# A change to a kernel

A Trainium2 kernel in raw Bass. Each change is traced through the code before it is run; then its result is given, and at the end why.

## The inputs

From the reference program:

~~~python
D_MODEL = 1024
BATCH = 1
SEQ = 128
DEPTH = 2
DEC_BATCH = 1
DEC_SEQ = 512
PAST_LEN = 128
GRID_W = 64
N_MIXERS = 2
N_ATTN_LAYERS = (DEPTH + N_MIXERS - 1) // N_MIXERS
N_SSD_LAYERS = DEPTH // N_MIXERS
N_HEADS = 16
N_KV_HEADS = 4
HEAD_DIM = D_MODEL // N_HEADS
KV_REP = N_HEADS // N_KV_HEADS
ROPE_THETA = 10000.0
Q_BLOCK = 128
SSD_EXPAND = 2
D_INNER = SSD_EXPAND * D_MODEL
SSD_HEAD_DIM = 64
SSD_HEADS = D_INNER // SSD_HEAD_DIM
SSD_GROUPS = 4
SSD_REP = SSD_HEADS // SSD_GROUPS
D_STATE = 128
D_CONV = 5
CHUNK = 128
CONV_DIM = D_INNER + 2 * SSD_GROUPS * D_STATE
IN_PROJ_DIM = D_INNER + CONV_DIM + 2 * SSD_HEADS
N_EXPERTS = 16
N_EXPERT_GROUPS = 4
EXPERTS_PER_GROUP = N_EXPERTS // N_EXPERT_GROUPS
TOP_K = 2
D_FF_EXPERT = D_MODEL // 4
EPS = 1e-6
kernel_name = "hybrid_gqa_ssd_moe_diffusion_step"
F32 = jnp.float32
~~~

The reference program's inputs, by name, type and shape:

~~~text
x_prompt: float32 [1, 128, 1024]
x_sample: float32 [1, 512, 1024]
c: float32 [1, 1024]
c_ctx: float32 [1024]
cache_k: float32 [1, 1, 128, 4, 64]
cache_v: float32 [1, 1, 128, 4, 64]
state_ssm: float32 [1, 1, 2, 32, 64, 128]
mod_w: float32 [2, 1024, 6144]
mod_b: float32 [2, 6144]
norm1_g: float32 [2, 1024]
norm2_g: float32 [2, 1024]
attn_w_qkv: float32 [1, 1024, 1536]
attn_q_norm_g: float32 [1, 64]
attn_k_norm_g: float32 [1, 64]
attn_w_o: float32 [1, 1024, 1024]
ssd_in_proj: float32 [1, 1024, 5184]
ssd_conv_w: float32 [1, 5, 3072]
ssd_conv_b: float32 [1, 3072]
ssd_dt_bias: float32 [1, 2, 32]
ssd_a_log: float32 [1, 2, 32]
ssd_d: float32 [1, 32]
ssd_norm_g: float32 [1, 2048]
ssd_out_proj: float32 [1, 2048, 1024]
router_w: float32 [1024, 16]
router_b: float32 [16]
expert_w_gate: float32 [2, 16, 1024, 256]
expert_w_up: float32 [2, 16, 1024, 256]
expert_w_down: float32 [2, 16, 256, 1024]
~~~

## The kernel

This version passes the check below. Parts that the changes do not touch are left out, as marked.

~~~python
import math
import numpy as np
import concourse.bass as bass
from concourse import mybir
from contextlib import ExitStack
F32 = mybir.dt.float32
I32 = mybir.dt.int32
U32 = mybir.dt.uint32
ALU = mybir.AluOpType
ACT = mybir.ActivationFunctionType
AX = mybir.AxisListType
P = 128
D = 1024
KD = D // P
# ... lines 15 to 27 left out
MAXT = (2 * TOK - NE) // P + NE + 1
MAXT += MAXT % 2
PG = 1024
# ... lines 31 to 37 left out
def tables():
    t = np.zeros((P, T_END), np.float32)
    r, c = np.arange(P)[:, None], np.arange(P)[None, :]
    for at, m in ((T_ID, r == c), (T_UP, r <= c), (T_LOW, r >= c), (T_GT, r > c), (T_LT, r < c), (T_ONE, r >= 0)):
        t[:, at:at + P] = m
# ... lines 43 to 63 left out
def backbone(nc, x_prompt, x_sample, c, c_ctx, cache_k, cache_v, state_ssm, mod_w, mod_b, norm1_g, norm2_g,
# ... lines 65 to 67 left out
    mod_d = nc.dram_tensor("mod_rows", (2, 2, 2, 3, D), F32, kind="Internal").ap()
    ctx = ExitStack()
    with ctx:
# ... lines 71 to 74 left out
        def sems(name, n):
            return [sem(f"{name}{i}") for i in range(n)]
        mem = sb("mem", [P, 50 * PG])
        tab = sb("tab", [P, T_END])
        ps = ctx.enter_context(nc.psum_tensor("ps", [P, 8, 512], F32))
        psf = ps[:, :, :].rearrange("p b n -> p (b n)")
        def page(at, n, parts=P):
            a = int(at * PG)
            return mem[0:parts, a:a + n]
        ident = tab[:, T_ID:T_ID + P]
        X = page(0, NT * D).rearrange("p (t n) -> p t n", t=NT)
        HT = page(5, KD * TOK).rearrange("p (k n) -> p k n", k=KD)
        WS = [page(10 + 4 * i, 4 * PG).rearrange("p (k n) -> p k n", k=KD) for i in range(3)]
        MB_ROWS = 3 * KD
        ROWS0 = page(33, P)
        COLS0 = page(33.125, P)
        bias_cols = COLS0[:, 2 * KD:2 * KD + 4 * MB_ROWS]
        g1_cols = COLS0[:, 2 * KD + 4 * MB_ROWS:].rearrange("p (l k) -> p l k", l=2)
        MODC = page(33.25, 8 * MB_ROWS).rearrange("p (c b) -> p c b", c=2)
# ... lines 94 to 99 stand in the diff
        CUM = small[:, :].rearrange("p (t d h) -> p t d h", t=NT, d=2)
        H = page(34, NT * D).rearrange("p (t n) -> p t n", t=NT)
        SQX = H[:, NT - 1, :]
        JUNK, G = page(39, D), page(40, D)
        ssq = sb("ssq", [P, 8])
        V = page(34, 6 * 256).rearrange("p (t n) -> p t n", t=6)
        QN = page(35.5, QK)
        SQ = page(36.75, QK)
        T2 = page(38, QK)
        QF = page(39.25, D)
        KDUP = page(40.25, 512).rearrange("p (g two d) -> p g two d", g=NKV, two=2)
        KDC = page(49, 512).rearrange("p (g two d) -> p g two d", g=NKV, two=2)
# ... lines 112 to 120 left out
        KBD = [page(at, 2 * P) for at in (25.75, 33.75, 35.5, 35.75)]
        PT = [page(at, 10 * 512).rearrange("p (a j n) -> p a j n", a=2, j=5) for at in (28, 36)]
# ... lines 123 to 154 left out
        def cut(at, *shape):
            v = route[:, at:at + math.prod(shape)]
# ... lines 157 to 202 left out
        WX = WS[0]
        WBC = page(14, 2048).rearrange("p (k n) -> p k n", k=KD)
        WDT = page(33, 512).rearrange("p (k n) -> p k n", k=KD)
        CWR = page(28, 3072, 6)
        DTB, AROW = page(32, 64), page(32, 128)[:, 64:128]
        sp0, sp1, sp2, sp3, sp4 = (page(28, 5 * 320)[:, 320 * i:320 * (i + 1)].rearrange("p (t d h) -> p t d h", t=NT, d=2)
                                   for i in range(5))
        CROWS = page(30.5, 3 * P)
        ZS = [page(33 + 0.5 * i, 512) for i in range(2)]
        ssy = sb("ssy", [P, NT, 4])
        ry = sb("ry", [P, NT])
        YT = [HT, page(44, KD * TOK).rearrange("p (k n) -> p k n", k=KD)]
        OM = [page(i, 512) for i in (42, 49)]
        WO = [[page(22, 4096).rearrange("p (k n) -> p k n", k=KD), WS[0]], [WS[2], WS[1]]]
        s_init, s_x = sem("s_init"), sem("s_x")
# ... lines 218 to 223 stand in the diff
        s_modst = sems("s_modst", 2)
        s_mb = sems("s_mb", 4)
        o_dve, o_act, o_pool = sem("o_dve"), sem("o_act"), sem("o_pool")
        s_amod = sem("s_amod")
        s_ss, s_var, s_sd = sem("s_ss"), sem("s_var"), sem("s_sd")
        s_hm, s_h, s_ht, s_hT = sem("s_hm"), sem("s_h"), sem("s_ht"), sem("s_hT")
        s_gqk, s_kv = sem("s_gqk"), sem("s_kv")
        s_qkv, s_sq, s_v, s_varq, s_sdq, s_qn, s_qg, s_t2, s_qf, s_tq, s_tqe = (
            sem(n) for n in "s_qkv s_sq s_v s_varq s_sdq s_qn s_qg s_t2 s_qf s_tq s_tqe".split())
        s_S, s_Sc, s_max, s_exp, s_T, s_ptd, s_pta, s_pv, s_oev, s_rx, s_rs, s_kz, s_Scc = (
            sem(n) for n in "s_S s_Sc s_max s_exp s_T s_ptd s_pta s_pv s_oev s_rx s_rs s_kz s_Scc".split())
        s_op, s_opm, s_x1 = (sem(n) for n in "s_op s_opm s_x1".split())
# ... lines 236 to 242 left out
        s_fso = sems("s_fso", 2)
        s_sub = sems("s_sub", 2)
        s_cst = sem("s_cst")
        s_cq = sems("s_cq", 2)
# ... lines 247 to 252 left out
        def moe_sems():
            names = "logit score sel pos slot sc xt xtc gu silu act at atc dn ycopy np all".split()
            m = {n: sem(f"s_e_{n}") for n in names}
            for n in "lgu ldn lxg yst gat".split():
                m[n] = sems(f"s_e_{n}", 2)
# ... lines 258 to 260 left out
        LED = {"pe": s_wused + [s_ip, s_yd, s_z, ES["dn"]],
               "act": [s_zs, s_yq, ES["xtc"], ES["ycopy"]] + s_fso + ES["yst"],
               "dve": [s_mcols, s_y, s_cbm, s_M, s_yz],
               "pool": [s_D]}
        MINP = 2 * TOK // P // 2
        block = ctx.enter_context(nc.Block())
        @block.sync
        def _(sp):
            sp.dma_start(tab[:, :], consts).then_inc(s_init, 16)
            sp.dma_start(ROWS0[0:KD, :], c_ctx.rearrange("(k p) -> k p", p=P)).then_inc(s_init, 16)
            sp.dma_start(ROWS0[KD:2 * KD, :], c[0, :].rearrange("(k p) -> k p", p=P)).then_inc(s_init, 16)
            sp.dma_start(ROWS0[2 * KD:2 * KD + 4 * MB_ROWS, :], mod_b.rearrange("l (b p) -> (l b) p", p=P)).then_inc(s_init, 16)
            sp.dma_start(ROWS0[2 * KD + 4 * MB_ROWS:P, :], norm1_g.rearrange("l (k p) -> (l k) p", p=P)).then_inc(s_init, 16)
# ... lines 274 to 288 stand in the diff
                for a in range(2):
                    for b in range(2):
                        sp.dma_start(WS[j][64 * a:64 * a + 64, 4 * b:4 * b + 4, :], wov[j, a, b]).then_inc(s_w[j], 16)
            load_wo(1)
# ... lines 293 to 301 stand in the diff
                         zeros.unsqueeze(1).to_broadcast([P, MAXT * 4, 256])).then_inc(s_clear, 16)
            sp.dma_start(RW[:, :, :], router_w.rearrange("(k p) e -> p k e", p=P)).then_inc(s_rw, 16)
            sp.dma_start(RB[:, :], router_b.partition_broadcast(P)).then_inc(s_rw, 16)
            def expert_loads(l):
                sp.wait_ge(ES["np"], l + 1)
                done = 0 if l == 0 else sp.value_load(npi[0:1, 0:1], min_val=MINP - 1, max_val=MAXT // 2 - 1) + 1
                trips = sp.value_load(npi[0:1, l:l + 1], min_val=MINP - 1, max_val=MAXT // 2 - 1)
                if l == 0:
                    sp.wait_ge(s_op, NT)
                gv = w_gate[l].rearrange("e (k p) f -> e p k f", p=P)
                uv = w_up[l].rearrange("e (k p) f -> e p k f", p=P)
# ... lines 313 to 319 left out
                def load_in(e, j):
                    sp.dma_start(WS[j][:, :, 0:FF], gv[e]).then_inc(ES["lgu"][j], 16)
                    sp.dma_start(WS[j][:, :, FF:2 * FF], uv[e]).then_inc(ES["lgu"][j], 16)
# ... lines 323 to 325 left out
                if l == 1:
                    sp.wait_ge(ES["dn"], done * 2 + 1)
# ... lines 328 to 333 left out
                with sp.Fori(0, trips) as i:
                    turn = i + done
# ... lines 336 to 350 left out
                sp.wait_ge(ES["dn"], (trips + done) * 2 + 1)
# ... lines 352 to 371 left out
            with sp.Fori(0, SG) as g:
# ... lines 373 to 393 left out
            sp.dma_start(WO[0][1], ov[0, 1]).then_inc(s_w[0], 16)
            sp.wait_ge(s_yo, 4 * SG)
            sp.dma_start(WO[1][0], ov[1, 0]).then_inc(s_w[2], 16)
# ... lines 397 to 399 left out
            sp.dma_start(WO[1][1], ov[1, 1]).then_inc(s_w[1], 16)
            sp.wait_ge(s_op2, 2 * NT)
            expert_loads(1)
        @block.tensor
        def _(pe):
            for s in LED["pe"]:
                pe.sem_inc(s, 1)
            def norm_transposes(nn):
                for t in range(NT):
                    n = nn * NT + t
                    pe.wait_ge(s_h, n + 1)
                    if n >= 2:
                        pe.wait_ge(s_hT, n - 1)
                    for k in range(KD):
# ... lines 414 to 447 stand in the diff
                    pe.wait_ge(s_kv, 48)
                    src = [KDC[:, :, :, :].rearrange("p g two d -> p (g two d)")]
                else:
                    pe.wait_ge(s_qf, t + 1)
                for r, s in enumerate(src):
# ... lines 453 to 476 stand in the diff
            turn_heads(NT)
            def scores(s):
                T, p = divmod(s, NH // 2)
                b = 2 * (s % 2)
                if s >= 2:
                    pe.wait_ge(s_exp, 2 * s - 2)
                k0, n = (0, P) if T == 0 else (P, 4 * P)
                for a in range(2):
                    half = slice(64 * a, 64 * a + 64)
                    last = nc.tensor.matmul(ps[:, b + a, 0:n], QT[half, p, T * P:(T + 1) * P], KT[half, p // 2, k0:k0 + n],
                                            start=True, stop=True)
# ... lines 488 to 518 left out
                    g = 2 * G + a
                    nc.tensor.matmul(ps[64 * a:64 * a + 64, 6, :], V[:, tile, g * HD:(g + 1) * HD], PT[q % 2][:, a, j, :],
                                     start=first, stop=final)
            def shares(q, after):
                pe.wait_ge(s_rx, q + 1)
                if after is not None:
                    pe.wait_ge(s_mcols, after + 2)
                for r in range(4):
                    last = nc.tensor.matmul(ps[:, 7, r * P:(r + 1) * P], RX[:, r].rearrange("p a d -> p (a d)"), ident,
                                            start=True, stop=True)
                last.then_inc(s_pv, 1)
            pe.wait_ge(s_qn, NT)
# ... lines 531 to 538 stand in the diff
                q, k = divmod(s - 1, 4)
                q = q - 1
                units, pieces = parts(s), blocks(q, k)
                if s < PAIRS:
                    scores(s)
                if "e" in units:
                    turn(s - 1, "e")
                for j in pieces:
                    values(q, j)
                if mod_number(s - 1) is not None:
                    pe.wait_ge(s_ms, mod_number(s - 1) + 1)
                    mod_turn()
# ... lines 551 to 575 stand in the diff
                for j in range(2):
                    for k in range(KD):
                        last = nc.tensor.matmul(ps[:, 4 + 2 * (t % 2) + j, :], HT[:, k, t * P:(t + 1) * P], WS[j][:, k, :],
                                                start=(k == 0), stop=(k == KD - 1))
                last.then_inc(s_op, 1)
            def moe(l):
                nn = 2 * l + 1
                norm_transposes(nn)
                pe.wait_ge(s_rw, 32)
                for t in range(NT):
                    pe.wait_ge(s_hT, nn * NT + t + 1)
                    for k in range(KD):
# ... lines 588 to 601 left out
                done = 0 if l == 0 else pe.value_load(npi[0:1, 0:1], min_val=MINP - 1, max_val=MAXT // 2 - 1) + 1
# ... lines 603 to 610 left out
                def gate_up(turn, j):
# ... lines 612 to 614 left out
                    for k in range(KD):
                        last = nc.tensor.matmul(ps[:, 2 + j, :], XGT[j][:, k, :], WS[j][:, k, :], start=(k == 0), stop=(k == KD - 1))
                    last.then_inc(ES["gu"], 1)
                def act_turned(turn, j):
# ... lines 619 to 622 left out
                    last.then_inc(ES["at"], 1)
# ... lines 624 to 632 left out
                rows_turned(done, 0)
                rows_turned(done, 1)
                gate_up(done, 0)
                with pe.Fori(0, trips) as i:
                    turn = i + done
# ... lines 638 to 645 left out
                final = trips + done
# ... lines 647 to 669 left out
            for d in range(2):
                for bank, m in ((4, MASK[d]), (5, PAST_[d])):
                    nc.tensor.matmul(ps[:, bank, 0:320].rearrange("p (t d h) -> p t d h", t=NT, d=2)[:, :, d, :],
# ... lines 673 to 683 left out
            with pe.Fori(0, SG) as g:
# ... lines 685 to 770 left out
                    last.then_inc(s_yd, 1)
            pe.wait_ge(s_zs, SG * NT + 1)
            for t in range(NT):
                for b in range(2):
                    n = 2 * t + b
                    pe.wait_ge(s_yz, 3 * NT + t + 2)
                    if n >= 2:
                        pe.wait_ge(s_yte, n - 1)
                    for k in range(KD):
                        last = nc.tensor.transpose(psf[:, b * 1024 + k * P:b * 1024 + (k + 1) * P],
                                                   Y[:, t, (b * KD + k) * P:(b * KD + k + 1) * P], ident)
                    last.then_inc(s_yt, 1)
# ... lines 783 to 792 stand in the diff
                    if n >= 4:
                        pe.wait_ge(s_om, n - 3)
                    if n == 0:
                        pe.wait_ge(s_y, SG * 5 + 1)
                    for b in range(2):
                        w = WO[a][b]
                        for k in range(KD):
                            last = nc.tensor.matmul(ps[:, 4 + n % 4, :], YT[b][:, k, t * P:(t + 1) * P], w[:, k, :],
                                                    start=(b == 0 and k == 0), stop=(b == 1 and k == KD - 1))
                    last.then_inc(s_op2, 1)
            moe(1)
        @block.scalar
        def _(act):
# ... lines 806 to 810 left out
            def norm_squares(nn):
# ... lines 812 to 815 left out
                nc.scalar.activation(ssq[:, 5:6], ssq[:, 0:1], ACT.Copy).then_inc(s_ss, 1)
                act.wait_ge(s_var, nn + 1)
                nc.scalar.activation(ssq[:, 0:NT], ssq[:, 0:NT], ACT.Sqrt).then_inc(s_sd, 1)
            def norm_columns(nn):
                for t in range(NT):
                    n = nn * NT + t
                    act.wait_ge(s_ht, n + 1)
                    nc.scalar.activation(HT[:, :, t * P:(t + 1) * P],
                                         psf[:, (n % 2) * 1024:(n % 2) * 1024 + 1024].rearrange("p (k n) -> p k n", k=KD),
                                         ACT.Copy).then_inc(s_hT, 1)
            def modulate(l):
                act.wait_ge(s_mc, l + 1)
                for k in range(KD // 2, KD):
                    for cc, (a, b) in enumerate(((0, SEQ), (SEQ, TOK))):
# ... lines 830 to 839 stand in the diff
            nc.scalar.activation(CONDP[:, :, 0:2], ps[:, 7, 0:16].rearrange("p (c k) -> p k c", c=2), ACT.Silu)
            nc.scalar.activation(COLS0, ps[:, 7, 0:P], ACT.Copy).then_inc(s_condS, 1)
            norm_squares(0)
# ... lines 843 to 849 stand in the diff
                    m = 3 * t + r
                    act.wait_ge(s_tq, m + 1)
                    nc.scalar.activation(d, ps[:, 6 + m % 2, :].rearrange("p (a n) -> p a n", a=4), ACT.Copy)\
# ... lines 853 to 858 stand in the diff
                act.wait_ge(s_varq, t + 1)
                nc.scalar.activation(rs[:, :], rs[:, :], ACT.Sqrt).then_inc(s_sdq, 1)
                if t >= 1:
                    head_columns(t - 1)
            head_columns(NT - 1)
            act.wait_ge(s_tq, 16)
            act.wait_ge(s_kz, 1)
            for g in range(NKV):
                for a in range(2):
                    half = slice(64 * a, 64 * a + 64)
                    last = nc.scalar.activation(KBD[g][half, a * P:(a + 1) * P], ps[half, 7, g * P:(g + 1) * P], ACT.Copy)
            last.then_inc(s_tqe, 1)
            def exponentials(s, a):
# ... lines 872 to 875 left out
                bank = 2 * (s % 2) + a
                if T == 0:
                    if s >= 4:
                        act.wait_ge(s_T, unit[2 * (s // 2) - 3, "c"] + 1)
                    nc.scalar.activation(PRC[s // 2 % 2][:, h % 4, :], ps[:, bank, 0:P],
# ... lines 881 to 884 left out
                nc.scalar.activation(PR[(2 * s + a) % 4], ps[:, bank, :],
# ... lines 886 to 890 left out
            def turned_out(pair):
# ... lines 892 to 895 left out
                nc.scalar.activation(PT[q % 2][:, pair // 2 % 2, 0:4, (2 * pair + 1) % 4 * P:((2 * pair + 1) % 4 + 1) * P],
                                     ps[:, 5, :].rearrange("p (j n) -> p j n", j=4), ACT.Copy).then_inc(s_pta, 1)
            def shares_out(q):
                act.wait_ge(s_pv, q + 1)
                if q >= 1:
                    act.wait_ge(s_oev, q)
                nc.scalar.activation(RS, ps[:, 7, :].rearrange("p (r n) -> p r n", r=4), ACT.Copy).then_inc(s_rs, 1)
            for s in range(DRAIN):
                q, k = divmod(s - 1, 4)
                if s < PAIRS:
                    exponentials(s, 0)
                    exponentials(s, 1)
                if k == 3 and q >= 1:
                    shares_out(q - 1)
# ... lines 910 to 916 stand in the diff
                    act.wait_ge(s_x1, l * NT + t + 1)
                    order(nc.scalar.activation(SQX, X[:, t, :], ACT.Square, accum_out=ssq[:, t:t + 1]))
                nc.scalar.activation(ssq[:, 5:6], ssq[:, 0:1], ACT.Copy).then_inc(s_ss, 1)
                act.wait_ge(s_var, nn + 1)
                nc.scalar.activation(ssq[:, 0:NT], ssq[:, 0:NT], ACT.Sqrt).then_inc(s_sd, 1)
                norm_columns(nn)
                act.wait_ge(ES["logit"], l + 1)
                nc.scalar.activation(score, ps[:, 4, 0:NT * NE].rearrange("p (t e) -> p t e", t=NT), ACT.Sigmoid)\
                    .then_inc(ES["score"], 1)
                act.wait_ge(ES["np"], l + 1)
                done = 0 if l == 0 else act.value_load(npi[0:1, 0:1], min_val=MINP - 1, max_val=MAXT // 2 - 1) + 1
                trips = act.value_load(npi[0:1, l:l + 1], min_val=MINP - 1, max_val=MAXT // 2 - 1)
                def rows_out(turn, j):
                    act.wait_ge(ES["xt"], turn * 2 + j + 1)
                    nc.scalar.activation(XGT[j], psf[:, 0:1024].rearrange("p (k n) -> p k n", k=KD), ACT.Copy)\
# ... lines 932 to 935 left out
                def act_out(turn, j):
                    act.wait_ge(ES["at"], turn * 2 + j + 1)
                    nc.scalar.activation(AT[j], ps[:, 4, 2 * j * P:2 * (j + 1) * P], ACT.Copy).then_inc(ES["atc"], 1)
                def result_out(turn, j, t):
                    act.wait_ge(ES["dn"], turn * 2 + j + 2)
                    act.wait_ge(ES["yst"][j], turn * 16 + 1)
                    nc.scalar.activation(YO[j], psf[:, 5 * 512:5 * 512 + D], ACT.Copy).then_inc(ES["ycopy"], 1)
                    act.wait_ge(ES["ycopy"], turn * 2 + j + 2)
                    act.dma_start(xs_d.rearrange("(a p) n -> a p n", p=P)[t], YO[j]).then_inc(ES["yst"][j], 16)
                rows_out(done, 0)
                rows_out(done, 1)
                gate(done, 0)
                with act.Fori(0, trips) as i:
                    turn = i + done
# ... lines 950 to 957 left out
                final = trips + done
# ... lines 959 to 963 left out
                for t in range(NT):
                    act.wait_ge(ES["gat"][t % 2], 32 * (t // 2 + 1 + l * (3 - t % 2)))
                    nc.scalar.activation(GY[t % 2][0], GY[t % 2][0], ACT.Copy, scale=gate2[:, 0, t:t + 1]).then_inc(ES["wa"], 1)
# ... lines 967 to 970 left out
            nc.scalar.activation(ssq[:, 5:6], ssq[:, 0:1], ACT.Copy).then_inc(s_ss, 1)
# ... lines 972 to 977 left out
            nc.scalar.activation(NGT, ps[:, 7, 144:160], ACT.Copy)
            nc.scalar.activation(CW, ps[:, 7, 0:144].rearrange("p (c j) -> p c j", j=6), ACT.Copy).then_inc(s_pre_act, 1)
# ... lines 980 to 986 left out
            for i, dst in enumerate((CUM, EA, sp0, CD)):
                nc.scalar.activation(dst, ps[:, (4, 4, 5, 7)[i], 0:320].rearrange("p (t d h) -> p t d h", t=NT, d=2),
                                     ACT.Copy if i == 0 else ACT.Exp).then_inc(s_pre_act, 1)
            act.wait_ge(s_pre_pe, 4)
            nc.scalar.activation(CROWS[:, 0:2 * P], ps[:, 0, 0:2 * P], ACT.Copy)
            nc.scalar.activation(CROWS[0:64, 2 * P:], ps[0:64, 0, 2 * P:3 * P], ACT.Copy).then_inc(s_pre_act, 1)
# ... lines 993 to 997 left out
            with act.Fori(0, SG) as g:
                act.wait_ge(s_D, g * 5 + 1)
                for st in range(9):
                    if st < 6:
                        b = 1024 * (st % 2)
                        act.wait_ge(s_ip, g * 6 + st + 2)
                        nc.scalar.activation(U[st % 2][:, 2:2 + DEC], psf[:, b:b + DEC], ACT.Copy).then_inc(o_u, 1)
                        nc.scalar.activation(U[st % 2][:, 4 + DEC:4 + DEC + SEQ], psf[:, b + 512:b + 512 + SEQ], ACT.Copy)\
# ... lines 1006 to 1020 left out
                    if st == 3 or 5 <= st:
# ... lines 1022 to 1024 left out
                        nc.scalar.activation(dst, psf[:, 2048:2048 + TOK].rearrange("p (t n) -> p t n", t=NT), ACT.Copy)\
                            .then_inc(s_txe, 1)
                for d in range(2):
                    act.wait_ge(s_rt, g * 2 + d + 1)
                    nc.scalar.activation(PV[:, d, 3 * d, :], ps[:, 6 + d, :], ACT.Copy).then_inc(s_rte, 1)
                for d in range(2):
                    act.wait_ge(s_st, g * 8 + 7 + d)
                    nc.scalar.activation(RAW[:, d].rearrange("p a n -> p (a n)"), ps[:, 4 + d, :], ACT.Copy).then_inc(s_fs, 1)
# ... lines 1033 to 1056 left out
        def _(dve):
# ... lines 1058 to 1067 left out
                dve.wait_ge(s_ss, nn + 1)
                nc.vector.tensor_scalar(ssq[:, 0:NT], ssq[:, 0:NT], 1.0 / D, EPS, ALU.mult, ALU.add).then_inc(s_var, 1)
                dve.wait_ge(s_sd, nn + 1)
                order(nc.vector.reciprocal(ssq[:, 0:NT], ssq[:, 0:NT]))
                for t in range(NT):
                    nc.vector.scalar_tensor_tensor(H[:, t, :], X[:, t, :], ssq[:, t:t + 1],
                                                   MB[half][:, 1, min(t, 1), :],
                                                   op0=ALU.mult, op1=ALU.mult).then_inc(s_hm, 1)
            def norm_plain(nn):
                dve.wait_ge(s_ss, nn + 1)
                nc.vector.tensor_scalar(ssq[:, 0:NT], ssq[:, 0:NT], 1.0 / D, EPS, ALU.mult, ALU.add).then_inc(s_var, 1)
                dve.wait_ge(s_sd, nn + 1)
# ... lines 1080 to 1087 stand in the diff
                nc.vector.tensor_tensor(MODC[:, :, bass.ds(n * 4, 4)], ps[:, 7, 0:8].rearrange("p (b c) -> p c b", c=2),
                                        bias_cols[:, bass.ds(n * 4, 4)].unsqueeze(1).to_broadcast([P, 2, 4]), ALU.add)\
# ... lines 1090 to 1096 stand in the diff
                    last = nc.vector.tensor_copy(AB[:, l, 1, cc, :], MODC[:, cc, first:first + KD])
                last.then_inc(s_mc, 1)
            def modulate(l):
                dve.wait_ge(s_mc, l + 1)
                dve.wait_ge(s_hT, (2 * l + 1) * NT)
                for k in range(KD // 2):
                    for cc, (a, b) in enumerate(((0, SEQ), (SEQ, TOK))):
                        last = nc.vector.tensor_scalar(HT[:, k, a:b], HT[:, k, a:b], AB[:, l, 0, cc, k:k + 1],
                                                       AB[:, l, 1, cc, k:k + 1], ALU.mult, ALU.add)
                last.then_inc(s_apd, 1)
# ... lines 1107 to 1121 stand in the diff
                dve.wait_ge(s_sdq, t + 1)
                order(nc.vector.reciprocal(rs[:, :], rs[:, :]))
                order(nc.vector.tensor_scalar(rs[:, 0:NH], rs[:, 0:NH], HD ** -0.5, None, ALU.mult))
                if t == 1:
                    dve.wait_ge(s_qf, 1)
                nc.vector.tensor_tensor(QN.rearrange("p (h d) -> p h d", d=HD),
                                        psf[:, b:b + QK].rearrange("p (h d) -> p h d", d=HD),
                                        rs[:, :].unsqueeze(2).to_broadcast([P, NH + NKV, HD]), ALU.mult).then_inc(s_qn, 1)
                dve.wait_ge(s_qg, t + 1)
                if t >= 1:
                    dve.wait_ge(s_t2, t)
                    cos = tab[:, T_COS + (t - 1) * HD:T_COS + t * HD].unsqueeze(1).to_broadcast([P, NH + NKV, HD])
# ... lines 1134 to 1172 left out
                hs = slice(8 * G, 8 * G + 8)
                dve.wait_ge(s_exp, 8 * q + 8)
                if T > 0:
                    order(nc.vector.tensor_tensor(den[:, hs], den[:, hs], denc[:, hs], ALU.add))
                order(nc.vector.reciprocal(rden[:, hs], den[:, hs]))
                if q >= 1:
                    dve.wait_ge(s_pv, q)
                nc.vector.tensor_copy(RX, rden[:, hs].rearrange("p (a r) -> p r a", a=2).unsqueeze(3)
                                      .to_broadcast([P, 4, 2, HD])).then_inc(s_rx, 1)
            def normed(q):
                T, G = divmod(q, 2)
                dve.wait_ge(s_rs, q + 1)
# ... lines 1185 to 1191 stand in the diff
                q = q - 1
                if s < PAIRS:
                    row_max(s)
                if "e" in parts(s):
                    turned(s - 1, "e")
                if mod_number(s - 1) is not None:
                    mod_columns(mod_number(s - 1))
                if "c" in parts(s):
                    turned(s - 1, "c")
                if k == 2 and 0 <= q < HALVES:
                    share_rows(q)
                if k == 3 and q >= 0:
# ... lines 1204 to 1210 stand in the diff
                dve.wait_ge(s_op, t + 1)
                b = 2048 + 1024 * (t % 2)
                if t >= 1:
                    dve.wait_ge(s_x1, t)
                nc.vector.tensor_tensor(JUNK, psf[:, b:b + D], MB[0][:, 2, min(t, 1), :], ALU.mult).then_inc(s_opm, 1)
            def moe(l):
                nn = 2 * l + 1
                norm_rows(nn)
                V_ = nc.vector
                dve.wait_ge(ES["score"], l + 1)
                dve.wait_ge(s_rw, 32)
                order(V_.tensor_tensor(biased, score, RB[:, :].unsqueeze(1).to_broadcast([P, NT, NE]), ALU.add))
# ... lines 1223 to 1283 left out
                done = 0 if l == 0 else dve.value_load(npi[0:1, 0:1], min_val=MINP - 1, max_val=MAXT // 2 - 1) + 1
                trips = dve.value_load(npi[0:1, l:l + 1], min_val=MINP - 1, max_val=MAXT // 2 - 1)
                with dve.Fori(0, trips + 1) as i:
                    turn = i + done
# ... lines 1288 to 1327 left out
            with dve.Fori(0, SG) as g:
# ... lines 1329 to 1422 left out
        def _(pool):
# ... lines 1424 to 1430 left out
            def store_modulation(q0, q1, n):
                pool.wait_ge(s_mrow, n)
                pool.dma_start(mod_d.rearrange("c l h f (m p) -> (l h f m) c p", p=P)[q0 * MB_ROWS:q1 * MB_ROWS],
                               MROW[0:(q1 - q0) * MB_ROWS]).then_inc(s_modst[n - 1], 16)
            def spread_modulation(l, half):
                if half == 0:
                    pool.dma_start(MB[0][:, 2], mod_d[:, l, 0, 2, :].partition_broadcast(P)).then_inc(s_mb[2 * l], 16)
                else:
                    for cc in range(2):
                        pool.dma_start(MB[1][:, :, cc, :], mod_d[cc, l, 1].partition_broadcast(P))\
                            .then_inc(s_mb[2 * l + 1], 16)
            nc.gpsimd.memset(CONDP, 0.0).then_inc(s_condZ, 1)
            nc.gpsimd.memset(mark[:, :], 0.0)
            nc.gpsimd.memset(zeros, 0.0).then_inc(s_zero, 1)
            pool.wait_ge(s_ht, NT)
            pool.dma_start(KDC[:, :, 0, :], cache_k[0, 0]).then_inc(s_kv, 16)
            pool.dma_start(KDC[:, :, 1, :], cache_k[0, 0]).then_inc(s_kv, 16)
            pool.dma_start(V[:, NT, :], cache_v[0, 0].rearrange("p g d -> p (g d)")).then_inc(s_kv, 16)
            store_modulation(0, 1, 1)
            pool.wait_ge(s_modst[0], 16)
            spread_modulation(0, 0)
            pool.wait_ge(s_gqk, 32)
            for t in range(NT):
                pool.wait_ge(s_qn, t + 1)
                nc.gpsimd.tensor_tensor(QN[:, 0:D].rearrange("p (h d) -> p h d", d=HD),
                                        QN[:, 0:D].rearrange("p (h d) -> p h d", d=HD),
                                        gqk[:, 0, :].unsqueeze(1).to_broadcast([P, NH, HD]), ALU.mult)
                nc.gpsimd.tensor_tensor(QN[:, D:QK].rearrange("p (h d) -> p h d", d=HD),
                                        QN[:, D:QK].rearrange("p (h d) -> p h d", d=HD),
                                        gqk[:, 1, :].unsqueeze(1).to_broadcast([P, NKV, HD]), ALU.mult).then_inc(s_qg, 1)
                if t >= 1:
                    pool.wait_ge(s_qg, t + 1)
                    sin = tab[:, T_SIN + (t - 1) * HD:T_SIN + t * HD].rearrange("p (a d) -> p a d", a=2)
                    qv = QN.rearrange("p (h a d) -> p a h d", a=2, d=HD // 2)
                    tv = T2.rearrange("p (h a d) -> p a h d", a=2, d=HD // 2)
                    if t >= 2:
                        pool.wait_ge(s_qf, t)
                    for a in range(2):
                        last = nc.gpsimd.tensor_tensor(tv[:, a], qv[:, 1 - a],
                                                       sin[:, a, :].unsqueeze(1).to_broadcast([P, NH + NKV, HD // 2]), ALU.mult)
                    last.then_inc(s_t2, 1)
            pool.wait_ge(s_qf, 1)
            pool.dma_start(new_k[0, 0].rearrange("p g d -> p (g d)"), KOUT).then_inc(s_out, 16)
            pool.dma_start(new_v[0, 0].rearrange("p g d -> p (g d)"), V[:, 0, :]).then_inc(s_out, 16)
            pool.wait_ge(s_qf, NT)
            for g in range(NKV):
                last = nc.gpsimd.memset(KBD[g], 0.0)
            last.then_inc(s_kz, 1)
            store_modulation(1, 4, 2)
            for t in range(NT):
                if t == 3:
                    pool.wait_ge(s_oev, HALVES)
                    pool.wait_ge(s_modst[1], 16)
                    spread_modulation(0, 1)
                    pool.dma_start(G, norm2_g[0].partition_broadcast(P)).then_inc(s_mb[1], 16)
                pool.wait_ge(s_opm, t + 1)
                nc.gpsimd.tensor_tensor(X[:, t, :], X[:, t, :], JUNK, ALU.add).then_inc(s_x1, 1)
            def moe(l):
                nn = 2 * l + 1
                norm_shift(nn)
                pool.wait_ge(ES["slot"], l + 1)
                if l == 0:
# ... lines 1493 to 1498 left out
                done = 0 if l == 0 else pool.value_load(npi[0:1, 0:1], min_val=MINP - 1, max_val=MAXT // 2 - 1) + 1
                trips = pool.value_load(npi[0:1, l:l + 1], min_val=MINP - 1, max_val=MAXT // 2 - 1)
                for j in range(2):
                    pool.wait_ge(ES["yst"][j], (trips + done) * 16 + 17)
# ... lines 1503 to 1522 left out
            spread_modulation(1, 0)
# ... lines 1524 to 1531 left out
            with pool.Fori(0, SG) as g:
# ... lines 1533 to 1551 left out
            spread_modulation(1, 1)
# ... lines 1553 to 1582 left out
~~~

## The check

Each version is built for the chip and then run in the instruction-level simulator with its race detector on. The run must end, and the outputs must be finite and agree with the reference within bounds. A version can fail by a data race, a semaphore race, a deadlock, NaN or inf, wrong values, a read of memory that it has not written, or a refusal by the build. The simulator fills memory that was never written with NaN and refuses most reads of bytes that still belong to an earlier tile.

## Change 1, to the kernel above

~~~diff
--- before.py
+++ after.py
@@ -94,6 +94,7 @@
         MS = page(22.25, 512)
         CONDP = page(22, KD * 32).rearrange("p (k c) -> p k c", c=32)
         MROW = page(33.5, 2 * P, 3 * MB_ROWS).rearrange("b (c n) -> b c n", c=2)
+        EX = [page(at, 4 * PG).rearrange("p (k n) -> p k n", k=KD) for at in (28, 23)]
         MB = [page(22 + 6 * i, 6 * D).rearrange("p (f c n) -> p f c n", f=3, c=2) for i in range(2)]
         small = sb("small", [P, NT * 2 * SH])
         AB = small[:, 0:8 * KD].rearrange("p (l a c k) -> p l a c k", l=2, a=2, c=2)
@@ -218,6 +219,7 @@
         s_condT, s_condS, s_condZ = sem("s_condT"), sem("s_condS"), sem("s_condZ")
         s_w = sems("s_w", 3)
         s_wused = sems("s_wused", 3)
+        s_ex, s_exused = sems("s_ex", 2), sems("s_exused", 2)
         s_mc, s_mt, s_mrow = sem("s_mc"), sem("s_mt"), sem("s_mrow")
         s_ms, s_mturn, s_mcols = sem("s_ms"), sem("s_mturn"), sem("s_mcols")
         s_apd, s_apa = sem("s_apd"), sem("s_apa")
@@ -274,15 +276,17 @@
             sp.dma_start(X[:, 0, :], x_prompt[0]).then_inc(s_x, 16)
             sp.dma_start(X[:, 1:NT, :], x_sample[0].rearrange("(t p) n -> p t n", p=P)).then_inc(s_x, 16)
             wv = [mod_w[l].rearrange("(k p) (b n) -> b p k n", p=P, n=512) for l in range(2)]
-            with sp.Fori(0, 2) as i:
-                for j in range(3):
-                    sp.wait_ge(s_wused[j], i + 1)
-                    sp.dma_start(WS[j], wv[0][i * 3 + j]).then_inc(s_w[j], 16)
             for j in range(3):
-                sp.wait_ge(s_wused[j], 3)
+                sp.dma_start(WS[j], wv[0][j]).then_inc(s_w[j], 16)
+            sp.dma_start(EX[0], wv[0][3]).then_inc(s_ex[0], 16)
+            for j in range(3):
+                sp.wait_ge(s_wused[j], 2)
                 sp.dma_start(WS[j], w_qkv[0].rearrange("(k p) (j n) -> j p k n", p=P, j=3)[j]).then_inc(s_w[j], 16)
             sp.dma_start(gqk[:, 0, :], q_g.partition_broadcast(P)).then_inc(s_gqk, 16)
             sp.dma_start(gqk[:, 1, :], k_g.partition_broadcast(P)).then_inc(s_gqk, 16)
+            sp.dma_start(EX[1], wv[0][4]).then_inc(s_ex[1], 16)
+            sp.wait_ge(s_exused[0], 1)
+            sp.dma_start(EX[0], wv[0][5]).then_inc(s_ex[0], 16)
             sp.wait_ge(s_qkv, NT)
             wov = w_o[0].rearrange("(b a r d) (j n) -> j a b d r n", b=2, a=2, r=4, j=2)
             def load_wo(j):
@@ -293,9 +297,9 @@
             for r0, rounds, l, b0 in ((0, 3, 0, 6), (3, 6, 1, 0)):
                 with sp.Fori(0, rounds) as i:
                     for m, j in enumerate((0, 2)):
-                        sp.wait_ge(s_wused[j], i + (r0 + 3))
+                        sp.wait_ge(s_wused[j], i + (r0 + 2))
                         sp.dma_start(WS[j], wv[l][i * 2 + (b0 + m)]).then_inc(s_w[j], 16)
-            sp.wait_ge(s_wused[0], 12)
+            sp.wait_ge(s_wused[0], 11)
             load_wo(0)
             sp.wait_ge(s_zero, 1)
             sp.dma_start(xs_d.rearrange("(p a) (b n) -> p (a b) n", p=P, n=256),
@@ -414,34 +418,31 @@
                         last = nc.tensor.transpose(psf[:, (n % 2) * 1024 + k * P:(n % 2) * 1024 + (k + 1) * P],
                                                    H[:, t, k * P:(k + 1) * P], ident)
                     last.then_inc(s_ht, 1)
-            def mod_chunk(j, n):
+            def mod_chunk(w, n, used):
                 pe.wait_ge(s_mcols, n + 1)
                 for k in range(KD):
                     q = 32 * (k % 4)
-                    last = nc.tensor.matmul(ps[q:q + 32, 7, :], CONDP[:, k, :], WS[j][:, k, :], start=(k < 4), stop=(k >= 4))
-                last.then_inc(s_wused[j], 1)
+                    last = nc.tensor.matmul(ps[q:q + 32, 7, :], CONDP[:, k, :], w[:, k, :], start=(k < 4), stop=(k >= 4))
+                last.then_inc(used, 1)
             def mod_turn():
                 for m in range(4):
                     last = nc.tensor.matmul(ps[:, 7, 2 * m:2 * m + 2], MS[:, m * P:(m + 1) * P], tab[:, T_SUM:T_END],
                                             start=True, stop=True)
                 last.then_inc(s_mturn, 1)
-            def mod_rows(q0, q1, n):
-                pe.wait_ge(s_mc, n)
+            def mod_rows(q0, q1, bank):
                 for cc in range(2):
-                    last = nc.tensor.transpose(ps[0:(q1 - q0) * MB_ROWS, 6, cc * P:(cc + 1) * P],
+                    last = nc.tensor.transpose(ps[0:(q1 - q0) * MB_ROWS, bank, cc * P:(cc + 1) * P],
                                                MODC[:, cc, q0 * MB_ROWS:q1 * MB_ROWS], ident)
                 last.then_inc(s_mt, 1)
             pe.wait_ge(s_init, 80)
             nc.tensor.transpose(ps[:, 7, 0:P], ROWS0, ident).then_inc(s_condT, 1)
             norm_transposes(0)
             pe.wait_ge(s_condS, 1)
-            with pe.Fori(0, 2) as i:
-                for j in range(3):
-                    pe.wait_ge(s_w[j], (i + 1) * 16)
-                    mod_chunk(j, i * 3 + j)
-                    pe.wait_ge(s_ms, i * 3 + (j + 1))
-                    mod_turn()
-            mod_rows(0, 1, 1)
+            for n in range(4):
+                pe.wait_ge(s_w[n] if n < 3 else s_ex[0], 16)
+                mod_chunk(WS[n] if n < 3 else EX[0], n, s_wused[n] if n < 3 else s_exused[0])
+                pe.wait_ge(s_ms, n + 1)
+                mod_turn()
             def turn_heads(t):
                 src = [QF[:, 0:512], QF[:, 512:1024], KDUP[:, :, :, :].rearrange("p g two d -> p (g two d)")]
                 if t == NT:
@@ -453,24 +454,38 @@
                     m = 3 * t + r
                     if m >= 2:
                         pe.wait_ge(s_tqe, m - 1)
+                    if r == 0 and t in (1, 2):
+                        pe.wait_ge(s_mcols, t + 5)
+                    if r == 0 and t == 3:
+                        pe.wait_ge(s_mrow, 1)
                     for a in range(4):
                         last = nc.tensor.transpose(ps[:, 6 + m % 2, a * P:(a + 1) * P], s[:, a * P:(a + 1) * P], ident)
                     last.then_inc(s_tq, 1)
             for j in range(3):
-                pe.wait_ge(s_w[j], 3 * 16)
+                pe.wait_ge(s_w[j], 2 * 16)
             pe.wait_ge(s_hT, NT)
             pe.wait_ge(s_apd, 1)
             pe.wait_ge(s_apa, 1)
-            pe.wait_ge(s_mrow, 1)
             for t in range(NT):
                 if t >= 2:
                     pe.wait_ge(s_qn, t - 1)
                     pe.wait_ge(s_v, t - 1)
                 for j in range(3):
+                    if j == 2 and t in (2, 3):
+                        pe.wait_ge(s_ex[3 - t], 16 * (t - 1))
+                        pe.wait_ge(s_tqe, 3 * (t - 1))
+                        mod_chunk(EX[3 - t], t + 2, s_exused[3 - t])
+                    if j == 2 and t == 4:
+                        pe.wait_ge(s_tqe, 9)
+                        pe.wait_ge(s_mcols, 7)
+                        mod_rows(0, 1, 7)
                     for k in range(KD):
                         last = nc.tensor.matmul(ps[:, 3 * (t % 2) + j, :], HT[:, k, t * P:(t + 1) * P], WS[j][:, k, :],
                                                 start=(k == 0), stop=(k == KD - 1))
                 last.then_inc(s_qkv, 1)
+                if t in (2, 3):
+                    pe.wait_ge(s_ms, t + 3)
+                    mod_turn()
                 if t >= 1:
                     turn_heads(t - 1)
             turn_heads(NT - 1)
@@ -531,8 +546,8 @@
             pe.wait_ge(s_v, NT)
             pe.wait_ge(s_tqe, 16)
             for n, j in enumerate((0, 2)):
-                pe.wait_ge(s_w[j], 64)
-                mod_chunk(j, 6 + n)
+                pe.wait_ge(s_w[j], 48)
+                mod_chunk(WS[j], 6 + n, s_wused[j])
                 pe.wait_ge(s_ms, 7 + n)
                 mod_turn()
             for s in range(DRAIN):
@@ -551,25 +566,26 @@
                 if mod_number(s) is not None:
                     n = mod_number(s)
                     j = (0, 2)[n % 2]
-                    pe.wait_ge(s_w[j], (1 + n // 2) * 16)
+                    pe.wait_ge(s_w[j], n // 2 * 16)
                     if q >= 1:
                         pe.wait_ge(s_oev, q)
-                    mod_chunk(j, n)
+                    mod_chunk(WS[j], n, s_wused[j])
                 if "c" in units:
                     turn(s - 1, "c")
                 if k == 3 and q >= 0:
                     shares(q, mod_number(s - 1))
                 if "o" in units:
                     turn(s - 1, "o")
-            pe.wait_ge(s_w[0], 16 * 16)
-            pe.wait_ge(s_w[1], 16 * 7)
+            pe.wait_ge(s_w[0], 16 * 15)
+            pe.wait_ge(s_w[1], 16 * 6)
             pe.wait_ge(s_ptd, len(by_dve))
             pe.wait_ge(s_pta, len(by_act))
             for t in range(NT):
                 pe.wait_ge(s_oev, 2 * t + 2)
                 if t == 1:
                     pe.wait_ge(s_oev, HALVES)
-                    mod_rows(1, 4, 2)
+                    pe.wait_ge(s_mc, 2)
+                    mod_rows(1, 4, 6)
                     pe.wait_ge(s_mrow, 2)
                 if t >= 2:
                     pe.wait_ge(s_opm, t - 1)
@@ -783,10 +799,10 @@
             for a in range(2):
                 if a == 0:
                     pe.wait_ge(s_wbc, 32 * SG + 16)
-                    pe.wait_ge(s_w[0], 16 * 17)
+                    pe.wait_ge(s_w[0], 16 * 16)
                 else:
-                    pe.wait_ge(s_w[2], 16 * 13)
-                    pe.wait_ge(s_w[1], 16 * 8)
+                    pe.wait_ge(s_w[2], 16 * 12)
+                    pe.wait_ge(s_w[1], 16 * 7)
                 for t in range(NT):
                     n = a * NT + t
                     pe.wait_ge(s_yte, 2 * t + 2)
@@ -830,10 +846,10 @@
                         last = nc.scalar.activation(HT[:, k, a:b], HT[:, k, a:b], ACT.Identity,
                                                     scale=AB[:, l, 0, cc, k:k + 1], bias=AB[:, l, 1, cc, k:k + 1])
                 last.then_inc(s_apa, 1)
-            def mod_rows_out(q0, q1, n):
+            def mod_rows_out(q0, q1, n, bank):
                 act.wait_ge(s_mt, n)
                 rows = (q1 - q0) * MB_ROWS
-                nc.scalar.activation(MROW[0:rows], ps[0:rows, 6, 0:2 * P].rearrange("b (c n) -> b c n", c=2), ACT.Copy)\
+                nc.scalar.activation(MROW[0:rows], ps[0:rows, bank, 0:2 * P].rearrange("b (c n) -> b c n", c=2), ACT.Copy)\
                     .then_inc(s_mrow, 1)
             act.wait_ge(s_condT, 1)
             act.wait_ge(s_condZ, 1)
@@ -843,7 +859,6 @@
             norm_columns(0)
             act.wait_ge(s_hT, NT)
             modulate(0)
-            mod_rows_out(0, 1, 1)
             def head_columns(t):
                 dst = [QT[:, 0:4, t * P:(t + 1) * P], QT[:, 4:8, t * P:(t + 1) * P], KT[:, :, t * P:(t + 1) * P]]
                 for r, d in enumerate(dst):
@@ -853,6 +868,8 @@
                         .then_inc(s_tqe, 1)
             for t in range(NT):
                 b = 3 * (t % 2) * 512
+                if t == 4:
+                    mod_rows_out(0, 1, 1, 7)
                 act.wait_ge(s_qkv, t + 1)
                 nc.scalar.activation(SQ, psf[:, b:b + QK], ACT.Square).then_inc(s_sq, 1)
                 nc.scalar.activation(V[:, t, :], psf[:, b + QK:b + QK + 256], ACT.Copy).then_inc(s_v, 1)
@@ -910,7 +927,7 @@
                 if "o" in parts(s):
                     turned_out(s - 1)
             act.wait_ge(s_modst[0], 16)
-            mod_rows_out(1, 4, 2)
+            mod_rows_out(1, 4, 2, 6)
             def moe(l):
                 nn = 2 * l + 1
                 for t in range(NT):
@@ -1080,8 +1097,8 @@
                 order(nc.vector.reciprocal(ssq[:, 0:NT], ssq[:, 0:NT]))
                 for t in range(NT):
                     nc.vector.tensor_scalar(H[:, t, :], X[:, t, :], ssq[:, t:t + 1], None, ALU.mult).then_inc(s_h, 1)
-            def mod_product(j, n, used):
-                dve.wait_ge(s_wused[j], used)
+            def mod_product(done, used):
+                dve.wait_ge(done, used)
                 nc.vector.tensor_copy(MS, ps[:, 7, :]).then_inc(s_ms, 1)
             def mod_columns(n):
                 dve.wait_ge(s_mturn, n + 1)
@@ -1090,7 +1107,7 @@
                     .then_inc(s_mcols, 1)
             def factors(l):
                 first = 2 * l * MB_ROWS
-                dve.wait_ge(s_mcols, (6, 24)[l] + 1)
+                dve.wait_ge(s_mcols, (4, 24)[l] + 1)
                 for cc in range(2):
                     nc.vector.scalar_tensor_tensor(AB[:, l, 0, cc, :], MODC[:, cc, first + KD:first + 2 * KD], 1.0, g1_cols[:, l],
                                                    op0=ALU.add, op1=ALU.mult)
@@ -1107,15 +1124,20 @@
             dve.wait_ge(s_x, 32)
             norm_plain(0)
             dve.wait_ge(s_condS, 1)
-            with dve.Fori(0, 2) as i:
-                for j in range(3):
-                    mod_product(j, i * 3 + j, i + 2)
-                    mod_columns(i * 3 + j)
+            for n in range(4):
+                if n < 3:
+                    mod_product(s_wused[n], 2)
+                else:
+                    mod_product(s_exused[0], 1)
+                mod_columns(n)
             factors(0)
             modulate(0)
             dve.wait_ge(s_gqk, 32)
             for t in range(NT):
                 b = 3 * (t % 2) * 512
+                if t in (2, 3):
+                    mod_product(s_exused[3 - t], t - 1)
+                    mod_columns(t + 2)
                 dve.wait_ge(s_sq, t + 1)
                 order(nc.vector.tensor_reduce(rs[:, :], SQ.rearrange("p (h d) -> p h d", d=HD), AX.X, ALU.add))
                 nc.vector.tensor_scalar(rs[:, :], rs[:, :], 1.0 / HD, EPS, ALU.mult, ALU.add).then_inc(s_varq, 1)
@@ -1185,7 +1207,7 @@
                 nc.vector.tensor_tensor(HT[:, 4 * G:4 * G + 4, T * P:(T + 1) * P],
                                         ps[:, 6, :].rearrange("p (r n) -> p r n", r=4), RS, ALU.mult).then_inc(s_oev, 1)
             for n, j in enumerate((0, 2)):
-                mod_product(j, 6 + n, 4)
+                mod_product(s_wused[j], 3)
                 mod_columns(6 + n)
             for s in range(DRAIN):
                 q, k = divmod(s - 1, 4)
@@ -1204,7 +1226,7 @@
                     normed(q)
                 if mod_number(s) is not None:
                     n = mod_number(s)
-                    mod_product((0, 2)[n % 2], n, 1 + n // 2)
+                    mod_product(s_wused[(0, 2)[n % 2]], n // 2)
             factors(1)
             dve.wait_ge(s_mb[0], 16)
             for t in range(NT):
~~~

### Trace

1. Hunks in order.
- New `EX[0]` at pages 28–32 and `EX[1]` at pages 23–27, each [P, 8, 512].
- New semaphores `s_ex`, `s_exused`, not in `LED`, so they start at 0.
- SP: chunks 0–2 go to `WS`, chunk 3 to `EX[0]`, then w_qkv, chunk 4 to `EX[1]`, chunk 5 to `EX[0]`.
- SP: later `s_wused` thresholds drop by 1.
- PE: `mod_chunk` takes buffer and semaphore; `mod_rows` takes a bank; four early chunks.
- PE: chunks 4 and 5 move into the qkv loop at t=2,3; `mod_rows(0,1,7)` at t=4; new waits in `turn_heads`.
- PE: later `s_w` thresholds drop by 16; `s_mc>=2` is now inline.
- ACT: `mod_rows_out(0,1,1,7)` moves to t=4.
- DVE: four early chunks, `factors(0)` waits `s_mcols>=5`, two more chunks at t=2,3, thresholds drop by 1.

2. Placement. NT=5, TOK=640, QK=1280. `CONDP` is 22–22.25, `MS` 22.25–22.75, so `EX[1]` clears both. `EX[0]` ends at 32, below `ROWS0` at 33. Printed overlaps are `KBD[0]` (25.75), `PT[0]` (28–33), `MB[0]` (22–28) and `MB[1]` (28–34). The placements of `QT`, `KT`, `KOUT` and `gqk` are left out (lines 112–120). No allocation grows.

3. Counts. `s_wused` starts at 1 (`LED["pe"]`). Chunks 0–2 raise each to 2, meeting SP `wait_ge(s_wused[j], 2)` and DVE `mod_product(s_wused[n], 2)`. `s_w` is 16, then 32 after w_qkv, matching `2 * 16`. The chunk 6/7 loads wait i+2=2 at i=0, give 48, and PE raises `s_wused` to 3, matching DVE. For n=8: `s_w` 64 = 8//2·16, `s_wused` 4 = n//2. After nine rounds `s_wused[0]`=11 and `s_w[0]`=11·16; four `load_wo` DMAs give 15·16. `s_w[1]` is 2·16+64 = 6·16. Later values 16·16, 12·16, 7·16 follow.

4. `factors(0)` reads `MODC` columns 0–15, written by `mod_columns(0..3)`. `s_mcols` starts at 1 and reaches 5. Enough columns are written before the read.

5. `s_ex`. `s_ex[0]` takes chunk 3 (16); chunk 5 is issued only after `s_exused[0]>=1`, which follows PE's wait for 16, so that wait is unambiguous. t=2 waits `s_ex[1]>=16`, t=3 waits `s_ex[0]>=32`. DVE waits `s_exused[1]>=1`, then `s_exused[0]>=2`. These agree.

6. Bank 7 at t=2. PE has issued `turn_heads(0)` (m=0,1,2 in banks 6,7,6) and waits `s_tqe>=3`, so ACT has emptied both. Does this wait close a cycle? ACT runs `head_columns(0)` in its t=1 pass, needing only `s_qkv>=2` and `s_varq>=2`. DVE reaches `mod_product` at t=2 after issuing its t=1 work, including `s_qf`. PE then waits `s_ms>=5`, runs `mod_turn`, and `turn_heads(1)` (m=3, bank 7) waits `s_mcols>=6`, set by `mod_columns(4)`. No cycle, and bank 7 is handed over in order.

7. t=3. PE waits `s_tqe>=6` (ACT's t=2 pass), `s_mcols>=6`, then `s_ms>=6`. `turn_heads(2)` waits `s_mcols>=7` at m=6, before m=7 writes bank 7. Ordered.

8. t=4. PE waits `s_qn>=3`, `s_v>=3`, `s_tqe>=9` (ACT's t=3 pass) and `s_mcols>=7`, then transposes `MODC` columns 0–23 into bank 7. ACT waits `s_mt>=1`, copies, raises `s_mrow`. `turn_heads(3)` m=9 waits `s_mrow>=1`. PE issues `mod_rows` before the `s_qkv` increment ACT waits on next, so nothing blocks. `MROW` (33.5–33.75) overlaps no printed live buffer until `KBD[1]` at 33.75.

9. Pool order. The pool code is unchanged: `store_modulation(0, 1, 1)` waits `s_mrow>=1`, then `pool.wait_ge(s_modst[0], 16)`, `spread_modulation(0, 0)`, and only then the loop that does `then_inc(s_qg, 1)`. No hunk touches the pool block, and these lines are printed as they stand. When is `s_mrow` first raised now? By `mod_rows_out(0, 1, 1, 7)` at ACT's t=4, after PE's `mod_rows` at t=4, j=2.

10. What does PE need to get there? After t=1 it calls `turn_heads(0)`, which waits `pe.wait_ge(s_qf, t + 1)` = 1. At t=2 it waits `s_qn>=1`, at t=3 `s_qn>=2`, at t=4 `s_qn>=3`. On DVE, after raising `s_qn` to 1 at t=0, the next line is `dve.wait_ge(s_qg, t + 1)`, a wait for `s_qg>=1`. The only printed increment of `s_qg` is in the pool loop, and `s_qg` is not in `LED`. So DVE stops at t=0 until pool enters its loop.

11. The cycle with numbers. Pool waits `s_mrow>=1`. `s_mrow` needs ACT at t=4, which needs `s_mt>=1` and, earlier, `s_varq>=2` from DVE's t=1 pass. `s_mt` needs PE at t=4, which needs `s_qn>=3` from DVE's t=2 pass. DVE cannot leave t=0 without `s_qg>=1`. `s_qg` needs pool past `s_mrow>=1`. The other `s_mrow` increment, `mod_rows_out(1, 4, 2, 6)`, comes later still. This corrects steps 6–8: their handovers are consistent, but they assumed pool was running, and they are never reached. Before the change, `mod_rows_out(0,1,1)` ran ahead of the qkv loop, so pool was released first.

12. Does anything fail before the stall? What runs includes the early loads, four chunks, `factors(0)`, `modulate(0)`, qkv matmuls for t=0 and t=1, ACT t=0 and t=1 up to `s_varq>=2`, DVE t=0 up to `s_qg`. The `EX[0]` load has no wait, but printed users of pages 28–32 come later. The reload is guarded by `s_exused[0]>=1`. `EX[1]` is written while `MB[0][:, 2]` (pages 26–28) would be the competing writer, and that spread sits behind `s_mrow`. The removed `pe.wait_ge(s_mrow, 1)` guarded bank 6, which is no longer used early. In the first four chunks each `mod_chunk` waits `s_mcols>=n+1`, as before. ACT's `head_columns(0)` is never reached, so `QT`/`KT` are not written against `EX`. Operands keep the shapes and engines of `WS` uses: fp32 SBUF in, PSUM out.

13. Remaining places. The `MB[0][:, 2]` spread over `EX[1]` would follow PE's t=4 transposes, hence the chunk-4 matmuls. `KBD[0]` memset waits `s_qf>=NT`. Neither adds a fault.

14. Weighing. The counts and bank handovers agree, and no printed access races before the stall. The cycle pool → `s_mrow` → ACT/PE at t=4 → `s_qn` → DVE → `s_qg` → pool holds on every schedule. The run is expected to stop in a deadlock early in the qkv loop, with PE held at `s_qf>=1` or sooner after.

Verdict before the run: it deadlocks (chance of passing: 2 in 100).

### Result

The version deadlocked.

~~~text
DeadlockException: Deadlock detected!
simulate(): machine quiescent with 48 timeline(s) still parked — deadlock:
  core 0 I-3904: parked on SemWait { wait: SyncWait { sync_type: semaphore, id: 145, ant_name: Some("s_varq"), wait_mode: sem_ge_imm, wait_value: Some(2), wait_reg: None }, receive_overhead_ns: 8 }
  core 0 I-5168: parked on SemWait { wait: SyncWait { sync_type: semaphore, id: 148, ant_name: Some("s_qg"), wait_mode: sem_ge_imm, wait_value: Some(1), wait_reg: None }, receive_overhead_ns: 7 }
[cut]
~~~

## Trying a fix

Step 11 found this fault: the parked waits for `s_varq` at 2 and `s_qg` at 1 are ACT's and DVE's places in its cycle. The message is cut. Pool's modulation hand-off must follow its query-key loop, before `store_modulation(1, 4, 2)`.

~~~diff
--- before.py
+++ after.py
@@ -1469,7 +1469,4 @@
             pool.dma_start(KDC[:, :, 1, :], cache_k[0, 0]).then_inc(s_kv, 16)
             pool.dma_start(V[:, NT, :], cache_v[0, 0].rearrange("p g d -> p (g d)")).then_inc(s_kv, 16)
-            store_modulation(0, 1, 1)
-            pool.wait_ge(s_modst[0], 16)
-            spread_modulation(0, 0)
             pool.wait_ge(s_gqk, 32)
             for t in range(NT):
@@ -1499,4 +1496,7 @@
                 last = nc.gpsimd.memset(KBD[g], 0.0)
             last.then_inc(s_kz, 1)
+            store_modulation(0, 1, 1)
+            pool.wait_ge(s_modst[0], 16)
+            spread_modulation(0, 0)
             store_modulation(1, 4, 2)
             for t in range(NT):
~~~

Pool now raises `s_qg` and `s_t2` for every tile without needing `s_mrow`, so DVE, PE and ACT can reach t=4. `spread_modulation(0, 0)` still follows the reads of `EX[1]` through `s_mrow`, and ACT's second `MROW` write still waits for `s_modst[0]`. No count changes. The remaining risk is a left-out buffer, such as `gqk`, `KOUT` or `zeros`, lying under `EX`, which the deadlock may have hidden. The printed placements make a pass more likely than not. Chance of passing: 77 in 100.

The patched version passed the check.

The run confirms that the cycle is gone, and the check found no fault in a left-out buffer behind it; the version was not run on a chip. The patch cures the fault and keeps the whole change. It gives up the overlap of store and spread with the last projection trip, since both now follow `pool.wait_ge(s_qf, NT)`. "Must follow" overstates: a place inside the loop, after trip t=2, likely serves too. `s_t2` rises only under `if t >= 1:`, not "for every tile".

## Why change 1 failed

The rule comes from the code: a wait must not precede, on its own queue, an increment that its producer needs. Before the change `mod_rows_out(0, 1, 1)` stood ahead of ScalarE's qkv loop, so pool's store was released before any `s_qg` was needed. A chip would hang too (not run): the Trainium skill, "Debugging Trainium Hangs", names unsatisfiable semaphore waits as a cause of hangs.

The trace in hindsight. Steps 9 to 11 decided it, and they hold. Step 2's list of printed overlaps is incomplete: `WO[0][0]` (pages 22–26), `CWR`, `sp0` to `sp4` (from page 28) and `CROWS` (30.5) also lie over `EX`, though their printed uses come after the attention layer. Steps 6 to 8 closed too early, as step 11 said: step 6's "No cycle" and step 8's "nothing blocks" are false for this version. Step 6 also wrote that `head_columns(0)` needs "only" `s_qkv` and `s_varq`, but its copies wait for `s_tq` too, which TensorE raises after its wait for `s_qf`. Steps 2 and 12 rested on left-out placements (`QT`, `KT`, `KOUT`, `gqk`), and step 6 on the left-out `s_qf` increment. Step 14's place for TensorE rested on the printed `pe.wait_ge(s_qf, t + 1)` and that same left-out increment. The patched version keeps the counts, the `EX` placements and the bank 7 handovers of steps 2 to 8, and the check accepts them.

To carry over. When an increment moves later, as here from before a loop into a late trip of it, find every wait that needs it, unchanged engines included. Check whether an increment that is needed to reach the new place sits behind that wait on the same queue.
